# Two hybrid layers: gated convolution, attention, feed-forward and per-layer input gating

A Trainium2 kernel in raw Bass, and a series of changes to it. Each change is traced through the code, then its result is given.

The kernel keeps the residual stream in `xs`, eight feature tiles of 128 partitions by 256 tokens, and runs `DEPTH` = 2 layers over it. The sync engine streams weight chunks into `w_raw`; the scalar engine rounds them into `w_hi`, the vector engine forms the remainder `w_lo`, and the tensor engine multiplies in three products per tile, `strip` by `strip`, into four rotating PSUM banks. The scalar engine applies the activations, roots and high halves, the vector engine the products, normalisations and low halves, and the GpSimd engine sums convolution taps and squares and loads the attention bias. All order between engines comes from counting semaphores such as `strip_done`, `bank_read`, `uhi_ready` and `ple_added`, whose wait values are computed from the layer and tile indices. A last normalisation of `xs` gives the output, which the sync engine stores.

## The inputs

The reference program's inputs, by name, type and shape:

~~~text
x: float32 [1, 256, 1024]
p: float32 [2, 1, 256, 256]
rel_table: float32 [32, 16]
norm_mix: float32 [2, 1024]
w_in: float32 [2, 1024, 9728]
attn_sinks: float32 [2, 16]
w_attn_out: float32 [2, 1024, 1024]
conv_dw: float32 [2, 31, 1024]
conv_dw_bias: float32 [2, 1024]
conv_ln_gain: float32 [2, 1024]
conv_ln_bias: float32 [2, 1024]
w_conv_out: float32 [2, 1024, 1024]
sc_conv: float32 [2, 3, 1024]
w_sc_out: float32 [2, 1024, 1024]
w_mix_out: float32 [2, 1024, 1024]
norm_ffn: float32 [2, 1024]
w_ffn_gate: float32 [2, 1024, 2816]
w_ffn_up: float32 [2, 1024, 2816]
w_ffn_down: float32 [2, 2816, 1024]
w_ple: float32 [2, 256, 1024]
norm_ple: float32 [2, 1024]
w_ple_gate: float32 [2, 1024, 1024]
norm_final: float32 [1024]
~~~

## The kernel

This version passes the check below. Parts that the changes do not touch are left out, as marked.

~~~python
from contextlib import ExitStack
import numpy as np
import concourse.bass as bass
from concourse import mybir
F32 = mybir.dt.float32
F32R = mybir.dt.float32r
ACT = mybir.ActivationFunctionType
ALU = mybir.AluOpType
AX_X = mybir.AxisListType.X
P = 128
D_MODEL = 1024
SEQ = 256
DEPTH = 2
CHUNK = 64
N_HEADS = 16
N_KV_HEADS = 4
HEAD_DIM = 64
CONV_WIDTH = 31
SC_WIDTH = 3
FFN_HIDDEN = 2816
PLE_DIM = 256
N_BUCKETS = 32
MAX_DISTANCE = 128
EPS = 1e-6
NEG_INF = -1e30
DT = D_MODEL // P
FT = FFN_HIDDEN // P
PT = PLE_DIM // P
QT = N_HEADS * HEAD_DIM // P
KT = N_KV_HEADS * HEAD_DIM // P
TB = SEQ // P
CPAD = CONV_WIDTH - 1
SPAD = SC_WIDTH - 1
BPC = 16
RING = 4
RAW_RING = 2
BANKS = 4
FA = 12
FB = FT - FA
SECTIONS = [("cglu", 2 * DT, DT), ("qkv", 2 * KT + QT, DT), ("sc", 3 * DT, DT), ("attn_out", 2 * DT, DT),
# ... lines 41 to 49 left out
STRIPS, CHUNKS = _s, _b // BPC
assert CHUNKS % RING == 0 and STRIPS % BANKS == 0
USES = STRIPS // BANKS
G_MIX, G_FFN, G_PLE, CONV_B, LN_G, LN_B = (DT * i for i in range(6))
SC_W = 6 * DT
CONV_W = SC_W + SC_WIDTH * DT
G_NEXT = CONV_W + CONV_WIDTH * DT
NPRM = G_NEXT + DT
UNITS = 2
REL = 2 * SEQ // 2 + CHUNK
KEYS = P + CHUNK
POOL_CONV = (0, 3, 4, 5, 6)
EARLY_CONV = (1, 2)
LATE_CONV = (7,)
POOL_ADDS = CONV_WIDTH - 1
POOL_STEPS = len(POOL_CONV) * POOL_ADDS
PRODUCTS = len(POOL_CONV) * CONV_WIDTH
PROD_RING = 4
CGLU_TAPS, QKV_TAPS, ATTN_TAPS = 5, 5, 4
CGLU_PRODUCTS, QKV_PRODUCTS, SC_PRODUCTS = 4, 4, 6
# ... lines 70 to 82 left out
CGLU_DONE, DVE_TAPS = _tap_order()
EARLY_TAPS = CONV_WIDTH * len(EARLY_CONV)
MEAN_AT, VAR_AT = 3, 6
AMID = 3
PLE_AHEAD = 3
def build(nc, x, p, wstream, prm, gain, sink_rows, table, onehot, ident, out):
    ctx = ExitStack()
    with ctx:
        def sb(name, shape, dt=F32):
            return ctx.enter_context(nc.sbuf_tensor(name, shape, dt))
        def sem(name):
            return ctx.enter_context(nc.semaphore(name))
        psum = [ctx.enter_context(nc.psum_tensor(f"bank{i}", [P, 512], F32)) for i in range(8)]
# ... lines 96 to 98 left out
        xs = sb("xs", [P, DT, SEQ])
        h_hi = sb("h_hi", [P, DT, SEQ], F32R)
        h_lo = sb("h_lo", [P, DT, SEQ], F32R)
        act_hi = sb("act_hi", [P, 2 * DT, SEQ], F32R)
        act_lo = sb("act_lo", [P, 2 * DT, SEQ], F32R)
        hf = sb("hf", [P, 4, SEQ])
        sq = sb("sq", [P, 2, SEQ])
        sqsum = sb("sqsum", [P, SEQ])
        rstd = sb("rstd", [P, SEQ])
        rstd_tok = sb("rstd_tok", [P, TB])
        y = xs[:, :, :].rearrange("p a b -> p (a b)").rearrange("p (b h f) -> p b h f", b=TB, h=2)
        gated = sb("gated", [P, 2, SEQ])
        prod = sb("prod", [P, 2, SEQ])
        part = hf[:, 2:4, :]
        ple_gates = [gated[:, 0, :], gated[:, 1, :], prod[:, 0, :], prod[:, 1, :]]
        cv = sb("cv", [P, DT, CPAD + SEQ])
        pacc = sb("pacc", [P, SEQ])
        cprod = sb("cprod", [P, PROD_RING, SEQ])
        cacc = {1: psum[5][:, 0:SEQ], 2: psum[5][:, SEQ:2 * SEQ], 7: psum[5][:, 0:SEQ]}
        mu = sb("mu", [P, SEQ])
        sq_last = [mu[:, :], sq[:, 1, :]]
        z = sb("z", [P, 2, SPAD + SEQ])
        zacc = sb("zacc", [P, 2, SEQ])
        qm = sb("qm", [P, DT, SEQ])
        kk = sb("kk", [P, KT, SEQ])
        vv = part
        v_tok = sb("v_tok", [P, TB, KT * P])
        bias = sb("bias", [P, N_HEADS, KEYS])
        probs = sb("probs", [P, 2, 2, P + SEQ])
        probs_t = sb("probs_t", [P, 2, P + SEQ])
        smx = sb("smx", [P, 2, TB, 2])
        snm = sb("snm", [P, 2, TB, 2])
        ssk = sb("ssk", [P, 2, TB, 2])
        ssum = sb("ssum", [P, 2, TB, 2])
# ... lines 133 to 145 left out
        rel_dram = nc.dram_tensor("rel_bias_by_distance", (N_HEADS, REL), F32, kind="Internal").ap()
        rel_rows = nc.dram_tensor("rel_bias_rows", (N_HEADS, P, REL), F32, kind="Internal").ap()
# ... lines 148 to 210 left out
        cvar_done = sem("cvar_done")
        cstd_ready = sem("cstd_ready")
        crstd_ready = sem("crstd_ready")
        cz_ready = sem("cz_ready")
        csilu_ready = sem("csilu_ready")
        conv_hi = sem("conv_hi")
        conv_lo = sem("conv_lo")
        mix_added = sem("mix_added")
        mix_ready = sem("mix_ready")
        mix_hi = sem("mix_hi")
        mix_lo = sem("mix_lo")
        ffn_hi = sem("ffn_hi")
        ffn_lo = sem("ffn_lo")
        p_hi = sem("p_hi")
        p_lo = sem("p_lo")
        ple_prod = sem("ple_prod")
        ple_added = sem("ple_added")
        xg_ready = sem("xg_ready")
        xt_done = sem("xt_done")
        out_act = sem("out_act")
        out_dve = sem("out_dve")
        out_stored = sem("out_stored")
        def wait_strip(eng, L, s):
            eng.wait_ge(strip_done, L * STRIPS + s + 1)
        def wait_read(eng, L, s, bank):
            eng.wait_ge(bank_read[bank], L * USES + s // BANKS + 2)
        def f32(ap):
            return ap.bitcast(F32)
        block = ctx.enter_context(nc.Block())
        @block.sync
        def _(sp):
            for k in range(2):
                sp.dma_start(xs[:, k * DT // 2:(k + 1) * DT // 2, :], x[:, k * DT // 2:(k + 1) * DT // 2, :]).then_inc(x_in[k], 16)
            half = BPC * P // 2
            sp.dma_start(w_raw[:, 0, 0:half], wstream[0][:, 0:half]).then_inc(half_loaded, 16)
            sp.dma_start(w_raw[:, 0, half:], wstream[0][:, half:]).then_inc(raw_loaded[0], 16)
            sp.dma_start(w_raw[:, 1, :], wstream[1]).then_inc(raw_loaded[1], 16)
            sp.dma_start(prms[:, :, :], prm).then_inc(prm_in, 16)
            with sp.Fori(1, DEPTH * CHUNKS // RAW_RING) as i:
                for j in range(RAW_RING):
                    sp.wait_ge(lo_ready, i * RAW_RING + j - RAW_RING + 1)
                    sp.dma_start(w_raw[:, j, :], wstream[i * RAW_RING + j]).then_inc(raw_loaded[j], 16)
            for b in range(TB):
                for h in range(2):
                    sp.wait_ge(out_dve if h else out_act, b + 1)
                    sp.dma_start(out[b, :, h * 512:(h + 1) * 512], y[:, b, h, :]).then_inc(out_stored, 16)
            sp.wait_ge(out_stored, 4 * 16)
        @block.tensor
        def _(pe):
            def mm3(bank, blk, hi, lo, first, last):
                slot, col = blk // BPC % RING, blk % BPC * P
                o = psum[bank][:, 0:SEQ]
                wh, wl = w_hi[:, slot, col:col + P], w_lo[:, slot, col:col + P]
                nc.tensor.matmul(o, wh, hi, start=first, stop=False, skip_group_check=True)
                nc.tensor.matmul(o, wh, lo, start=False, stop=False, skip_group_check=True)
                return nc.tensor.matmul(o, wl, hi, start=False, stop=last, skip_group_check=True)
            def strip(L, s, blk, src, ktiles, ds=0, dc=0, ready=None, amid=None, half=False):
                hi, lo, t0 = src
                bank = s % BANKS
                pe.wait_ge(bank_read[bank], L * USES + ds + s // BANKS + 1)
                for k in range(ktiles):
                    if half and k == 0:
                        pe.wait_ge(half_low, 1)
                    elif (blk + k) % BPC == 0 or k == 0:
                        pe.wait_ge(lo_ready, L * CHUNKS + dc + (blk + k) // BPC + 1)
                    if ready is not None:
                        ready(k)
                    if amid is not None and k == AMID:
                        amid()
                    mm = mm3(bank, blk + k, hi[:, t0 + k, :], lo[:, t0 + k, :], k == 0, k == ktiles - 1)
                mm.then_inc(strip_done, 1)
            def strip_quad(L, s, blk, n):
                for k in range(DT):
                    for part in range(2):
                        pe.wait_ge(hlo_ready if part else hhi_ready, (L * 3 + n) * DT + k + 1)
                        for e in range(4):
                            if k == part == 0:
                                pe.wait_ge(bank_read[(s + e) % BANKS], L * USES + (s + e) // BANKS + 1)
                            if k == part == 0 and e % 2 == 0:
                                pe.wait_ge(lo_ready, L * CHUNKS + blk // BPC + e // 2 + 1)
                            o = psum[(s + e) % BANKS][:, 0:SEQ]
                            slot, col = (blk + e * DT) // BPC % RING, (blk + e * DT + k) % BPC * P
                            wh, wl = w_hi[:, slot, col:col + P], w_lo[:, slot, col:col + P]
                            if part == 0:
                                nc.tensor.matmul(o, wh, h_hi[:, k, :], start=k == 0, stop=False, skip_group_check=True)
                                nc.tensor.matmul(o, wl, h_hi[:, k, :], start=False, stop=False, skip_group_check=True)
                            else:
                                mm = nc.tensor.matmul(o, wh, h_lo[:, k, :], start=False, stop=k == DT - 1,
                                                      skip_group_check=True)
                            if part and k == DT - 1:
                                mm.then_inc(strip_done, 1)
            h_src = (h_hi, h_lo, 0)
            u_src = (act_hi, act_lo, 0)
            def unscaled_ready(uq):
                return lambda k: pe.wait_ge(ulo_ready, uq * DT + k + 1)
            def scaled_ready(q):
                return lambda k: pe.wait_ge(hlo_ready, q * DT + k + 1)
            def mean_square(q):
                pe.wait_ge(sqsum_ready, q + 1)
                nc.tensor.matmul(psum[4][:, 0:SEQ], ones[:, :], sqsum[:, :], start=True, stop=False)
                for e in range(2):
                    pe.wait_ge(sq_ready, 2 * q + e + 1)
                    mm = nc.tensor.matmul(psum[4][:, 0:SEQ], ones[:, :], sq_last[e], start=False, stop=e == 1)
                mm.then_inc(ms_ready, 1)
            pe.wait_ge(tab_in, 32)
            nc.tensor.matmul(psum[5][0:N_HEADS, 0:REL], tab[:, :], hot, start=True, stop=True).then_inc(rel_made, 1)
            pe.wait_ge(consts_set, 1)
            pe.wait_ge(idt_in, 16)
            strip(0, 0, 0, u_src, DT, ready=unscaled_ready(0), half=True)
            for L in range(DEPTH):
# ... lines 321 to 326 left out
                def v_transpose():
                    for b in range(TB):
                        for t in range(KT):
                            if b == 0:
                                wait_read(pe, L, S0["qkv"] + KT + t, (S0["qkv"] + KT + t) % BANKS)
                            mm = nc.tensor.transpose(psum[6][:, b * KT * P + t * P:b * KT * P + (t + 1) * P],
                                                     vv[:, t, b * P:(b + 1) * P], idt[:, :])
                    mm.then_inc(vt_done, 1)
                def scores(t):
                    s = S0["qkv"] + 2 * KT + t
                    wait_read(pe, L, s, s % BANKS)
                    for e in range(2):
# ... lines 339 to 343 left out
                        nc.tensor.matmul(psum[4 + e][:, P:P + KEYS], qm[rows, t, P:SEQ], kk[rows, t // 4, CHUNK:SEQ],
                                         start=True, stop=True).then_inc(s_done, 1)
                def probs_transpose(t):
                    for e in range(2):
# ... lines 348 to 376 left out
                def branch(name, i, src, ready, js=range(RING)):
                    for j in js:
                        s, blk = S0[name] + 2 * j, BPC * (C0[name] + j)
                        strip(L, s, blk, h_src, DT, ds=2 * i, dc=RING * i)
                        strip(L, s + 1, blk + DT, src, DT, ds=2 * i, dc=RING * i,
                              ready=ready if j == 0 else None)
                def tiles_ready(sm, base):
                    return lambda k: pe.wait_ge(sm, base + k + 1)
                with pe.Fori(0, 2) as i:
                    branch("attn_out", i, (act_hi, act_lo, 0), tiles_ready(attn_lo, L * QT))
                sc_src = (act_hi, act_lo, DT)
                branch("sc_out", 0, sc_src, tiles_ready(sc_lo, L * DT), js=range(MEAN_AT))
                pe.wait_ge(csum_step, L * 2 * (DT - 1) + DT - 1)
                nc.tensor.matmul(psum[4][:, 0:SEQ], ones[:, :], sqsum[:, :], start=True, stop=True).then_inc(cmean_done, 1)
                branch("sc_out", 0, sc_src, None, js=range(MEAN_AT, VAR_AT))
                pe.wait_ge(csum_step, L * 2 * (DT - 1) + 2 * (DT - 1))
                nc.tensor.matmul(psum[4][:, 0:SEQ], ones[:, :], sqsum[:, :], start=True, stop=True).then_inc(cvar_done, 1)
                branch("sc_out", 0, sc_src, None, js=range(VAR_AT, DT))
                with pe.Fori(0, 2) as i:
                    branch("conv_out", i, (act_hi, act_lo, 0), tiles_ready(conv_lo, L * DT))
                def plain(name, n, ktiles, src, ready):
                    for m in range(n):
                        strip(L, S0[name] + m, BPC * C0[name] + m * ktiles, src, ktiles, ready=ready if m == 0 else None)
                plain("mix_out", DT, DT, (act_hi, act_lo, DT), tiles_ready(mix_lo, L * DT))
                def ffn_chunk(name, j, ds=0, dc=0, ready=None):
                    s, blk = S0[name] + 2 * j, BPC * (C0[name] + j)
                    strip(L, s, blk, h_src, DT, ds=ds, dc=dc, ready=ready)
                    strip(L, s + 1, blk + DT, h_src, DT, ds=ds, dc=dc)
# ... lines 405 to 422 left out
                for m in range(DT):
                    if m == PLE_AHEAD:
                        mean_square(L * 3 + 2)
                    strip(L, S0["ple"] + m, BPC * C0["ple"] + m * PT, (act_hi, act_lo, FA), PT)
                strip_quad(L, S0["ple_gate"], BPC * C0["ple_gate"], 2)
                for m in range(4, DT):
                    strip(L, S0["ple_gate"] + m, BPC * C0["ple_gate"] + DT * m, h_src, DT)
                if L < DEPTH - 1:
                    strip(L, STRIPS, BPC * CHUNKS, u_src, DT, ready=unscaled_ready(L * 2 + 2))
            def transpose_x(t):
                pe.wait_ge(xg_ready, t + 1)
                for b in range(TB):
                    mm = nc.tensor.transpose(psum[4 + 2 * b + t // 4][:, t % 4 * P:(t % 4 + 1) * P],
                                             qm[:, t, b * P:(b + 1) * P], idt[:, :])
                mm.then_inc(xt_done, 1)
            for t in range(DT - 1):
                transpose_x(t)
            wait_read(pe, DEPTH - 1, S0["ple_gate"] + 4, 0)
            pe.wait_ge(sqsum_ready, 3 * DEPTH + 1)
            pe.wait_ge(sq_ready, 6 * DEPTH + 2)
            for b in range(TB):
                rows = slice(b * P, (b + 1) * P)
                nc.tensor.matmul(psum[0][:, b:b + 1], sqsum[:, rows], ones[:, 0:1], start=True, stop=False)
                nc.tensor.matmul(psum[0][:, b:b + 1], sq_last[0][:, rows], ones[:, 0:1], start=False, stop=False)
                mm = nc.tensor.matmul(psum[0][:, b:b + 1], sq_last[1][:, rows], ones[:, 0:1], start=False, stop=True)
            mm.then_inc(ms_ready, 1)
            transpose_x(DT - 1)
        @block.scalar
        def _(act):
            act.dma_start(gain0[:, :], gain).then_inc(gain_in, 16)
            act.dma_start(tab[:, :], table).then_inc(tab_in, 16)
            act.dma_start(hot, onehot).then_inc(tab_in, 16)
            act.dma_start(idt[:, :], ident).then_inc(idt_in, 16)
            act.dma_start(sinks[:, :, :], sink_rows).then_inc(sinks_in, 16)
            def copy(o, i, **kw):
                return nc.scalar.activation(o, i, ACT.Identity, **kw)
            def round_chunk(L, n, after=None, dc=0, dn=0):
                act.wait_ge(raw_loaded[n % RAW_RING],
                            (L * (CHUNKS // RAW_RING) + dn // RAW_RING + n // RAW_RING + 1) * 16 if isinstance(dn, int)
                            else (L * (CHUNKS // RAW_RING) + dn + n // RAW_RING + 1) * 16)
                if after is not None:
                    act.wait_ge(strip_done, L * STRIPS + after)
                copy(w_hi[:, n % RING, :], w_raw[:, n % RAW_RING, :]).then_inc(hi_ready, 1)
            def load_root_table():
                nc.scalar.activation(unused[:, :], eps[:, :], ACT.Sqrt)
            def square_last(ready, before=None):
                if before is None:
                    load_root_table()
                for e in range(2):
                    ready(DT - 2 + e)
                    if before is not None:
                        before(DT - 2 + e)
                    nc.scalar.activation(sq_last[e], xs[:, DT - 2 + e, :], ACT.Square).then_inc(sq_ready, 1)
            def root(q):
                act.wait_ge(ms_ready, q + 1)
                nc.scalar.activation(rstd[:, :], psum[4][:, 0:SEQ], ACT.Sqrt, bias=eps[:, :]).then_inc(std_ready, 1)
            def round_h(q):
                for t in range(DT):
                    act.wait_ge(hf_ready, q * DT + t + 1)
                    copy(h_hi[:, t, :], hf[:, t % 4, :]).then_inc(hhi_ready, 1)
            act.wait_ge(consts_set, 2)
            load_root_table()
            act.wait_ge(gain_in, 16)
            for t in range(DT):
                if t % (DT // 2) == 0:
                    act.wait_ge(x_in[t // (DT // 2)], 16)
                copy(act_hi[:, t, :], xs[:, t, :], scale=gain0[:, t:t + 1]).then_inc(uhi_ready, 1)
            act.wait_ge(rel_made, 1)
            copy(rel_bias, psum[5][0:N_HEADS, 0:REL]).then_inc(rel_copied, 1)
            for k in range(2):
                half = slice(k * BPC * P // 2, (k + 1) * BPC * P // 2)
                act.wait_ge(raw_loaded[0] if k else half_loaded, 16)
                copy(w_hi[:, 0, half], w_raw[:, 0, half]).then_inc(hi_ready if k else half_ready, 1)
            for k in range(2):
                half = slice(k * DT // 2, (k + 1) * DT // 2)
# ... lines 498 to 501 left out
            for L in range(DEPTH):
                def after_chunk(c, i=0):
                    if c + RING >= CHUNKS:
                        if L < DEPTH - 1:
                            round_chunk(L, c + RING, AFTER[c])
                    elif isinstance(i, int):
                        round_chunk(L, c + RING, AFTER[c])
                    else:
                        round_chunk(L, c + RING, 2 * RING * i + AFTER[c], dn=(RING // RAW_RING) * i)
                def activate(u, s, func, partner, ds=0):
                    bank = s % BANKS
                    act.wait_ge(strip_done, L * STRIPS + 4 * ds + s + 1)
                    if partner is not None:
                        act.wait_ge(bank_read[partner % BANKS], L * USES + ds + partner // BANKS + 2)
                    nc.scalar.activation(gated[:, u % 2, :], psum[bank][:, 0:SEQ], func).then_inc(bank_read[bank], 1)
                made = [0]
                def added(n):
                    b, k = divmod(n, CONV_WIDTH)
                    return L * POOL_STEPS + b * POOL_ADDS + max(k, 1)
# ... lines 521 to 532 left out
                def raw_activate(u, s, func):
                    wait_read(act, L, s, s % BANKS)
                    nc.scalar.activation(gated[:, u % 2, :], gated[:, u % 2, :], func).then_inc(gate_done, 1)
# ... lines 536 to 570 left out
                def copy_probs(t):
                    for e in range(2):
                        act.wait_ge(pt_done, L * 2 * QT + 2 * t + e + 1)
                        if t > 0:
                            act.wait_ge(pv_done, L * QT + t)
                        copy(probs_t[:, e, :], psum[6 + e][:, 0:P + SEQ]).then_inc(pt_copied, 1)
                def round_attn(t):
                    act.wait_ge(pv_done, L * QT + t + 1)
                    copy(act_hi[:, t, :], psum[6][:, 0:SEQ]).then_inc(attn_hi, 1)
                def round_sc(t):
                    g = S0["sc"] + 3 * t + 2
                    wait_read(act, L, g, g % BANKS)
                    copy(act_hi[:, DT + t, :], prod[:, t % 2, :]).then_inc(sc_hi, 1)
# ... lines 584 to 601 left out
                def branch_gates(name, u0, j, partner, chunk=True):
                    activate(u0 + j, S0[name] + 2 * j, ACT.Sigmoid, partner)
                    if chunk:
                        after_chunk(C0[name] + j - 1)
                def dev_squares(t):
                    act.wait_ge(dev_ready, L * DT + t + 1)
                    if t >= 2:
                        act.wait_ge(csum_step, L * 2 * (DT - 1) + DT - 1 + max(1, t - 2))
                    nc.scalar.activation(sq[:, t % 2, :], cv[:, t, CPAD:], ACT.Square).then_inc(csq_ready, 1)
                def conv_silu(t):
                    act.wait_ge(cz_ready, L * DT + t + 1)
                    nc.scalar.activation(cv[:, t, CPAD:], cv[:, t, CPAD:], ACT.Silu,
                                         scale=prms[:, L, LN_G + t:LN_G + t + 1],
                                         bias=prms[:, L, LN_B + t:LN_B + t + 1]).then_inc(csilu_ready, 1)
                def round_conv(t):
                    act.wait_ge(csilu_ready, L * DT + t + 1)
                    copy(act_hi[:, t, :], cv[:, t, CPAD:]).then_inc(conv_hi, 1)
# ... lines 619 to 647 left out
                def strip_added(name):
                    return lambda t: wait_read(act, L, S0[name] + t, (S0[name] + t) % BANKS)
                def unscaled_high(t, col):
                    copy(act_hi[:, t, :], xs[:, t, :], scale=prms[:, L, col + t:col + t + 1]).then_inc(uhi_ready, 1)
# ... lines 652 to 667 left out
                for j in range(UNITS):
                    s = S0["ffn_a"] + 2 * j + 1
                    wait_read(act, L, s, s % BANKS)
                    act.nop(nofuse=True)
                    copy(act_hi[:, j, :], prod[:, j % 2, :]).then_inc(ffn_hi, 1)
                    if j > 0:
                        after_chunk(C0["ffn_a"] + j - 1)
                def ffn_unit(name, f0, j, i=0, chunk=True):
                    ds = i * 2
                    s = S0[name] + 2 * j
                    activate(5 * DT + f0 + j, s, ACT.Silu, s - 3, ds=ds)
                    if chunk:
                        after_chunk(C0[name] + j - 1, i)
                    bank = (s + 1) % BANKS
                    act.wait_ge(bank_read[bank], L * USES + ds + (s + 1) // BANKS + 2)
                    act.nop(nofuse=True)
                    copy(act_hi[:, j + i * RING, :], prod[:, j % 2, :]).then_inc(ffn_hi, 1)
                for j in range(UNITS, RING):
                    ffn_unit("ffn_a", 0, j)
# ... lines 687 to 696 left out
                act.wait_ge(p_loaded, (L + 1) * 16)
                copy(act_hi[:, FA:FA + PT, :], p_in[:, :, :]).then_inc(p_hi, 1)
                for c in range(-1, DT * FB // BPC - 1):
                    after_chunk(C0["down_b"] + c)
                square_last(strip_added("down_b"))
                for t in range(DT):
                    s = S0["ple"] + t
                    wait_strip(act, L, s)
                    copy(qm[:, t, :], psum[s % BANKS][:, 0:SEQ]).then_inc(bank_read[s % BANKS], 1)
                    if t == PLE_AHEAD - 1:
                        root(L * 3 + 2)
                round_h(L * 3 + 2)
                after_chunk(C0["down_b"] + DT * FB // BPC - 1)
                after_chunk(C0["ple"])
                def next_high(t):
                    if L < DEPTH - 1:
                        unscaled_high(t, G_NEXT)
                    else:
                        copy(qm[:, t, :], xs[:, t, :], scale=prms[:, L, G_NEXT + t:G_NEXT + t + 1]).then_inc(xg_ready, 1)
                for t in range(DT):
                    s = S0["ple_gate"] + t
                    wait_strip(act, L, s)
                    if t >= 4:
                        act.wait_ge(ple_prod, L * DT + t - 3)
                    nc.scalar.activation(ple_gates[t % 4], psum[s % BANKS][:, 0:SEQ], ACT.Sigmoid
                                         ).then_inc(bank_read[s % BANKS], 1)
                    if t % 2 == 0 and t > 0:
                        for u in (t - 2, t - 1):
                            act.wait_ge(ple_added, L * DT + u + 1)
                            next_high(u)
                    if t == 3:
                        after_chunk(C0["ple_gate"])
                square_last(lambda t: act.wait_ge(ple_added, L * DT + t + 1), before=next_high)
                for c in (1, 2):
                    after_chunk(C0["ple_gate"] + c)
                load_root_table()
            act.wait_ge(ms_ready, 3 * DEPTH + 1)
            nc.scalar.activation(rstd_tok[:, :], psum[0][:, 0:TB], ACT.Sqrt, bias=eps[:, :]).then_inc(std_ready, 1)
            act.wait_ge(rstd_ready, 3 * DEPTH + 1)
            act.wait_ge(xt_done, DT)
            for b in range(TB):
                copy(y[:, b, 0, :], psum[4 + 2 * b][:, :], scale=rstd_tok[:, b:b + 1]).then_inc(out_act, 1)
        @block.vector
        def _(dve):
            for b in range(BANKS):
                nc.vector.memset(psum[b][:, 0:1], 0.0).then_inc(bank_read[b], 1)
            nc.vector.memset(ones[:, :], 1.0 / D_MODEL).then_inc(consts_set, 1)
            nc.vector.memset(eps[:, :], EPS).then_inc(consts_set, 1)
            nc.vector.memset(cv[:, :, 0:CPAD], 0.0)
            nc.vector.memset(z[:, :, 0:SPAD], 0.0)
            nc.vector.memset(probs[:, :, :, P:P + CHUNK], 0.0).then_inc(dve_set, 1)
            def low_chunk(L, n, after=None, dn=0):
                dve.wait_ge(hi_ready, L * CHUNKS + dn + n + 1)
                if after is not None:
                    dve.wait_ge(strip_done, L * STRIPS + after)
                nc.vector.tensor_tensor(w_lo[:, n % RING, :], w_raw[:, n % RAW_RING, :], f32(w_hi[:, n % RING, :]),
                                        ALU.subtract).then_inc(lo_ready, 1)
            def low(o, value, hi, sm):
                nc.vector.tensor_tensor(o, value, f32(hi), ALU.subtract).then_inc(sm, 1)
            def inverse(q):
                dve.wait_ge(std_ready, q + 1)
                nc.vector.reciprocal(rstd[:, :], rstd[:, :]).then_inc(rstd_ready, 1)
                dve.wait_ge(rstd_ready, q + 1)
            def norm(q, L, col):
                inverse(q)
                normalise_tiles(q, L, col)
            def normalise_tiles(q, L, col, tiles=range(DT)):
                def split(t):
                    dve.wait_ge(hhi_ready, q * DT + t + 1)
                    low(h_lo[:, t, :], hf[:, t % 4, :], h_hi[:, t, :], hlo_ready)
                for t in tiles:
# ... lines 768 to 771 left out
                    nc.vector.scalar_tensor_tensor(out=hf[:, t % 4, :], in0=xs[:, t, :], in1=rstd[:, :],
                                                   scalar=prms[:, L, col + t:col + t + 1],
                                                   op0=ALU.mult, op1=ALU.mult).then_inc(hf_ready, 1)
                    if t == DT - 1:
                        split(DT - 2)
                        split(DT - 1)
            def unscaled_low(uq, t, g):
                dve.wait_ge(uhi_ready, uq * DT + t + 1)
                nc.vector.scalar_tensor_tensor(out=act_lo[:, t, :], in0=xs[:, t, :], scalar=g, in1=f32(act_hi[:, t, :]),
                                               op0=ALU.mult, op1=ALU.subtract).then_inc(ulo_ready, 1)
            dve.wait_ge(gain_in, 16)
            for t in range(DT):
# ... lines 784 to 801 left out
            for L in range(DEPTH):
                def raw_gate(u, s):
                    wait_strip(dve, L, s)
                    nc.vector.tensor_tensor(gated[:, u % 2, :], psum[s % BANKS][:, 0:SEQ], rstd[:, :],
                                            ALU.mult).then_inc(bank_read[s % BANKS], 1)
                def raw_product(o, u, s, n):
                    dve.wait_ge(gate_done, L * 2 * UNITS + n + 1)
                    nc.vector.tensor_tensor(gated[:, u % 2, :], gated[:, u % 2, :], rstd[:, :],
                                            ALU.mult).then_inc(gate_scaled, 1)
                    dve.wait_ge(gate_scaled, L * 2 * UNITS + n + 1)
                    wait_strip(dve, L, s)
                    nc.vector.tensor_tensor(o, psum[s % BANKS][:, 0:SEQ], gated[:, u % 2, :],
                                            ALU.mult).then_inc(bank_read[s % BANKS], 1)
# ... lines 815 to 822 left out
                def after_chunk(c, i=0):
                    if c + RING >= CHUNKS:
                        if L < DEPTH - 1:
                            low_chunk(L, c + RING, AFTER[c])
                    elif isinstance(i, int):
                        low_chunk(L, c + RING, AFTER[c])
                    else:
                        low_chunk(L, c + RING, 2 * RING * i + AFTER[c], dn=RING * i)
                def gate_product(o, u, s, ds=0):
                    dve.wait_ge(strip_done, L * STRIPS + 4 * ds + s + 1)
                    dve.wait_ge(bank_read[(s - 1) % BANKS], L * USES + ds + (s - 1) // BANKS + 2)
                    nc.vector.tensor_tensor(o, psum[s % BANKS][:, 0:SEQ], gated[:, u % 2, :],
                                            ALU.mult).then_inc(bank_read[s % BANKS], 1)
                at = [0]
                def tap_count(t, k):
                    return L * len(DVE_TAPS) + DVE_TAPS.index((t, k)) + 1
# ... lines 839 to 882 left out
                def denominators(t):
                    r = t % 2
                    dve.wait_ge(exp_done, L * 2 * QT + 2 * t + 2)
                    nc.vector.tensor_tensor(srec[:, r, :, :], sden[:, r, :, :], ssum[:, r, :, :], ALU.add).then_inc(den_ready, 1)
                    dve.wait_ge(den_ready, L * QT + t + 1)
                    nc.vector.reciprocal(smx[:, r, :, :], srec[:, r, :, :]).then_inc(rec_ready, 1)
# ... lines 889 to 897 left out
                def low_attn(t):
                    dve.wait_ge(attn_hi, L * QT + t + 1)
                    low(act_lo[:, t, :], psum[6][:, 0:SEQ], act_hi[:, t, :], attn_lo)
                def zstep(t, k):
                    return (L * DT + t) * SC_WIDTH + k + 1
# ... lines 903 to 915 left out
                def low_sc(t):
                    dve.wait_ge(sc_hi, L * DT + t + 1)
                    low(act_lo[:, DT + t, :], prod[:, t % 2, :], act_hi[:, DT + t, :], sc_lo)
# ... lines 919 to 985 left out
                def add_strip(name, t):
                    s = S0[name] + t
                    wait_strip(dve, L, s)
                    nc.vector.tensor_tensor(xs[:, t, :], psum[s % BANKS][:, 0:SEQ], xs[:, t, :],
                                            ALU.add).then_inc(bank_read[s % BANKS], 1)
                def ffn_gain(t):
                    return prms[:, L, G_FFN + t:G_FFN + t + 1]
# ... lines 993 to 1054 left out
                def next_gain(t):
                    return prms[:, L, G_NEXT + t:G_NEXT + t + 1]
                for t in range(DT):
                    s = S0["ple_gate"] + t
                    wait_read(dve, L, s, s % BANKS)
                    nc.vector.tensor_tensor(qm[:, t, :], qm[:, t, :], ple_gates[t % 4], ALU.mult).then_inc(ple_prod, 1)
                    if t % 2 or t == DT - 2:
                        for u in (t - 1, t) if t < DT - 2 else (t,):
                            dve.wait_ge(ple_prod, L * DT + u + 1)
                            nc.vector.tensor_tensor(xs[:, u, :], xs[:, u, :], qm[:, u, :], ALU.add).then_inc(ple_added, 1)
                    if t % 2 and t > 1 and L < DEPTH - 1:
                        for u in (t - 3, t - 2):
                            unscaled_low(L * 2 + 2, u, next_gain(u))
                    if t == DT - 1:
                        if L < DEPTH - 1:
                            for u in (t - 1, t):
                                unscaled_low(L * 2 + 2, u, next_gain(u))
                    if t == 3:
                        after_chunk(C0["ple_gate"])
                for c in (1, 2):
                    after_chunk(C0["ple_gate"] + c)
            dve.wait_ge(std_ready, 3 * DEPTH + 1)
            nc.vector.reciprocal(rstd_tok[:, :], rstd_tok[:, :]).then_inc(rstd_ready, 1)
            dve.wait_ge(rstd_ready, 3 * DEPTH + 1)
            dve.wait_ge(xt_done, DT)
            for b in range(TB):
                nc.vector.tensor_scalar(y[:, b, 1, :], psum[5 + 2 * b][:, :], rstd_tok[:, b:b + 1], None,
                                        ALU.mult).then_inc(out_dve, 1)
        @block.gpsimd
        def _(pool):
            def sum_squares(q, ready):
                base = (q - 1) * (2 * DT - 6)
                for t in range(DT - 2):
                    ready(t)
                    if t > 0:
                        pool.wait_ge(sqsum_step, base + 2 * t - 1)
                    o = sq[:, 0, :] if t else sqsum[:, :]
                    nc.gpsimd.tensor_tensor(o, xs[:, t, :], xs[:, t, :], ALU.mult).then_inc(sqsum_step, 1)
                    if t > 0:
                        pool.wait_ge(sqsum_step, base + 2 * t)
                        nc.gpsimd.tensor_tensor(sqsum[:, :], sqsum[:, :], sq[:, 0, :], ALU.add
                                                ).then_inc(sqsum_step if t < DT - 3 else sqsum_ready, 1)
            pool.wait_ge(rel_copied, 1)
            pool.dma_start(rel_dram, rel_bias).then_inc(rel_stored, 16)
# ... lines 1099 to 1101 left out
            skewed = bass.AP(tensor=rel_rows.tensor, offset=P - 1, ap=[[REL - 1, P], [P * REL, N_HEADS], [1, KEYS]])
            def load_bias():
                pool.wait_ge(rel_stored, 32)
                pool.dma_start(bias[:, :, :], skewed).then_inc(bias_in, 16)
            def mask_bias():
                pool.wait_ge(bias_in, 16)
                nc.gpsimd.memset(bias[0:CHUNK, :, P:KEYS], NEG_INF).then_inc(bias_ready, 1)
                pool.wait_ge(bias_ready, 1)
                nc.gpsimd.memset(bias[CHUNK:P, :, 0:CHUNK], NEG_INF).then_inc(bias_ready, 1)
                pool.wait_ge(bias_ready, 2)
            pool.wait_ge(dve_set, 1)
            for L in range(DEPTH):
                for b, t in enumerate(POOL_CONV):
                    for k in range(1, CONV_WIDTH):
                        n = b * CONV_WIDTH + k
                        if L == b == 0 and k == CONV_WIDTH // 2:
                            load_bias()
                        pool.wait_ge(prod_ready, L * PRODUCTS + n + 1)
                        if n > 1:
                            pool.wait_ge(pool_step, L * POOL_STEPS + b * POOL_ADDS + k - 1)
                        a = cprod[:, (n - 1) % PROD_RING, :] if k == 1 else pacc[:, :]
                        o = pacc[:, :] if k < POOL_ADDS else cv[:, t, CPAD:]
                        nc.gpsimd.tensor_tensor(o, a, cprod[:, n % PROD_RING, :], ALU.add).then_inc(pool_step, 1)
                    if L == b == 0:
                        mask_bias()
                pool.wait_ge(pool_step, (L + 1) * POOL_STEPS)
                for n, t in enumerate(POOL_CONV[1:] + EARLY_CONV + LATE_CONV):
                    if t == EARLY_CONV[0]:
                        pool.wait_ge(conv_step, L * len(DVE_TAPS) + EARLY_TAPS)
                    if t == LATE_CONV[0]:
                        pool.wait_ge(conv_step, (L + 1) * len(DVE_TAPS))
                    if n:
                        pool.wait_ge(csum_step, L * 2 * (DT - 1) + n)
                    a = sqsum[:, :] if n else cv[:, POOL_CONV[0], CPAD:]
                    nc.gpsimd.tensor_tensor(sqsum[:, :], a, cv[:, t, CPAD:], ALU.add).then_inc(csum_step, 1)
                for t in range(DT):
                    if t >= 1:
# ... lines 1139 to 1141 left out
                        a = sq[:, 0, :] if t == 1 else sqsum[:, :]
                        nc.gpsimd.tensor_tensor(sqsum[:, :], a, sq[:, t % 2, :], ALU.add).then_inc(csum_step, 1)
                s = S0["sc"] + 3 * DT - 1
                wait_read(pool, L, s, s % BANKS)
                pool.nop(nofuse=True)
                pool.dma_start(p_in[:, :, :], p[:, L, :, :]).then_inc(p_loaded, 16)
                def strip_added(name):
                    return lambda t: wait_read(pool, L, S0[name] + t, (S0[name] + t) % BANKS)
                sum_squares(L * 3 + 1, strip_added("mix_out"))
                sum_squares(L * 3 + 2, strip_added("down_b"))
                sum_squares(L * 3 + 3, lambda t: pool.wait_ge(ple_added, L * DT + t + 1))
def _bucket_one_hot():
    rel = np.arange(REL) - (P - 1) - CHUNK
    half, exact = N_BUCKETS // 2, N_BUCKETS // 4
    n = np.abs(rel)
    far = exact + (np.log(np.maximum(n, 1).astype(np.float32) / np.float32(exact))
                   / np.float32(np.log(MAX_DISTANCE / exact)) * np.float32(half - exact)).astype(np.int32)
    bucket = np.where(rel > 0, half, 0) + np.where(n < exact, n, np.minimum(far, half - 1))
    return (np.arange(N_BUCKETS)[:, None] == bucket[None, :]).astype(np.float32)
def _head_order():
    group = N_HEADS // N_KV_HEADS
    return [group * (2 * (t // group) + e) + t % group for t in range(QT) for e in range(2)]
def _feature_order():
    return np.concatenate([np.arange(h * HEAD_DIM, (h + 1) * HEAD_DIM) for h in _head_order()])
# ... lines 1166 to 1172 left out
        def cols(mat, m):
            arr, o = mat
            return arr[l][:, o + m * P:o + (m + 1) * P]
        def rows(name):
            return (a[name], 0)
# ... lines 1178 to 1198 left out
def _tiles(v):
    return np.moveaxis(v.reshape(v.shape[:-1] + (-1, P)), -1, 0)
# ... lines 1201 to 1209 left out
def kernel(**inputs):
# ... lines 1211 to 1224 left out
        "onehot": _bucket_one_hot(),
        "ident": np.eye(P, dtype=np.float32),
    }
    nc = bacc.Bacc("TRN2", target_bir_lowering=False, num_devices=1)
    args = []
    for name in arrays:
        arrays[name] = np.ascontiguousarray(arrays[name])
        args.append(nc.dram_tensor(f"in_{name}", arrays[name].shape, mybir.dt.from_np(arrays[name].dtype),
                                   kind="ExternalInput").ap())
    args.append(nc.dram_tensor("out_y", (TB, P, D_MODEL), F32, kind="ExternalOutput").ap())
    build(nc, *args)
    r = run_bass_kernel_spmd(nc, [{f"in_{name}": v for name, v in arrays.items()}], core_ids=[0])
    y = r.results[0]["out_y"]
    return np.ascontiguousarray(y).reshape(1, SEQ, D_MODEL)
~~~

## The check

Each version is built for the chip and then run in the instruction-level simulator with its race detector on. The run must end, and the outputs must be finite and agree with the reference within bounds. A version can fail by a data race (a PSUM bank conflict among them), a semaphore race, a deadlock, NaN or inf, wrong values, a read of memory that it has not written, or a refusal by the build. The simulator fills memory that was never written with NaN and refuses most reads of bytes that still belong to an earlier tile.

## Change 1, to the kernel above

~~~diff
--- before.py
+++ after.py
@@ -225,10 +225,7 @@
         p_lo = sem("p_lo")
         ple_prod = sem("ple_prod")
         ple_added = sem("ple_added")
-        xg_ready = sem("xg_ready")
-        xt_done = sem("xt_done")
-        out_act = sem("out_act")
-        out_dve = sem("out_dve")
+        out_ready = sem("out_ready")
         out_stored = sem("out_stored")
         def wait_strip(eng, L, s):
             eng.wait_ge(strip_done, L * STRIPS + s + 1)
@@ -250,10 +247,9 @@
                 for j in range(RAW_RING):
                     sp.wait_ge(lo_ready, i * RAW_RING + j - RAW_RING + 1)
                     sp.dma_start(w_raw[:, j, :], wstream[i * RAW_RING + j]).then_inc(raw_loaded[j], 16)
-            for b in range(TB):
-                for h in range(2):
-                    sp.wait_ge(out_dve if h else out_act, b + 1)
-                    sp.dma_start(out[b, :, h * 512:(h + 1) * 512], y[:, b, h, :]).then_inc(out_stored, 16)
+            for k in range(4):
+                sp.wait_ge(out_ready, 2 * k + 2)
+                sp.dma_start(out[:, 2 * k:2 * k + 2, :], xs[:, 2 * k:2 * k + 2, :]).then_inc(out_stored, 16)
             sp.wait_ge(out_stored, 4 * 16)
         @block.tensor
         def _(pe):
@@ -429,24 +425,7 @@
                     strip(L, S0["ple_gate"] + m, BPC * C0["ple_gate"] + DT * m, h_src, DT)
                 if L < DEPTH - 1:
                     strip(L, STRIPS, BPC * CHUNKS, u_src, DT, ready=unscaled_ready(L * 2 + 2))
-            def transpose_x(t):
-                pe.wait_ge(xg_ready, t + 1)
-                for b in range(TB):
-                    mm = nc.tensor.transpose(psum[4 + 2 * b + t // 4][:, t % 4 * P:(t % 4 + 1) * P],
-                                             qm[:, t, b * P:(b + 1) * P], idt[:, :])
-                mm.then_inc(xt_done, 1)
-            for t in range(DT - 1):
-                transpose_x(t)
-            wait_read(pe, DEPTH - 1, S0["ple_gate"] + 4, 0)
-            pe.wait_ge(sqsum_ready, 3 * DEPTH + 1)
-            pe.wait_ge(sq_ready, 6 * DEPTH + 2)
-            for b in range(TB):
-                rows = slice(b * P, (b + 1) * P)
-                nc.tensor.matmul(psum[0][:, b:b + 1], sqsum[:, rows], ones[:, 0:1], start=True, stop=False)
-                nc.tensor.matmul(psum[0][:, b:b + 1], sq_last[0][:, rows], ones[:, 0:1], start=False, stop=False)
-                mm = nc.tensor.matmul(psum[0][:, b:b + 1], sq_last[1][:, rows], ones[:, 0:1], start=False, stop=True)
-            mm.then_inc(ms_ready, 1)
-            transpose_x(DT - 1)
+            mean_square(3 * DEPTH)
         @block.scalar
         def _(act):
             act.dma_start(gain0[:, :], gain).then_inc(gain_in, 16)
@@ -708,11 +687,6 @@
                 round_h(L * 3 + 2)
                 after_chunk(C0["down_b"] + DT * FB // BPC - 1)
                 after_chunk(C0["ple"])
-                def next_high(t):
-                    if L < DEPTH - 1:
-                        unscaled_high(t, G_NEXT)
-                    else:
-                        copy(qm[:, t, :], xs[:, t, :], scale=prms[:, L, G_NEXT + t:G_NEXT + t + 1]).then_inc(xg_ready, 1)
                 for t in range(DT):
                     s = S0["ple_gate"] + t
                     wait_strip(act, L, s)
@@ -723,19 +697,17 @@
                     if t % 2 == 0 and t > 0:
                         for u in (t - 2, t - 1):
                             act.wait_ge(ple_added, L * DT + u + 1)
-                            next_high(u)
+                            unscaled_high(u, G_NEXT)
                     if t == 3:
                         after_chunk(C0["ple_gate"])
+                def next_high(t):
+                    if L < DEPTH - 1:
+                        unscaled_high(t, G_NEXT)
                 square_last(lambda t: act.wait_ge(ple_added, L * DT + t + 1), before=next_high)
                 for c in (1, 2):
                     after_chunk(C0["ple_gate"] + c)
                 load_root_table()
-            act.wait_ge(ms_ready, 3 * DEPTH + 1)
-            nc.scalar.activation(rstd_tok[:, :], psum[0][:, 0:TB], ACT.Sqrt, bias=eps[:, :]).then_inc(std_ready, 1)
-            act.wait_ge(rstd_ready, 3 * DEPTH + 1)
-            act.wait_ge(xt_done, DT)
-            for b in range(TB):
-                copy(y[:, b, 0, :], psum[4 + 2 * b][:, :], scale=rstd_tok[:, b:b + 1]).then_inc(out_act, 1)
+            root(3 * DEPTH)
         @block.vector
         def _(dve):
             for b in range(BANKS):
@@ -1062,7 +1034,7 @@
                         for u in (t - 1, t) if t < DT - 2 else (t,):
                             dve.wait_ge(ple_prod, L * DT + u + 1)
                             nc.vector.tensor_tensor(xs[:, u, :], xs[:, u, :], qm[:, u, :], ALU.add).then_inc(ple_added, 1)
-                    if t % 2 and t > 1 and L < DEPTH - 1:
+                    if t % 2 and t > 1:
                         for u in (t - 3, t - 2):
                             unscaled_low(L * 2 + 2, u, next_gain(u))
                     if t == DT - 1:
@@ -1073,13 +1045,10 @@
                         after_chunk(C0["ple_gate"])
                 for c in (1, 2):
                     after_chunk(C0["ple_gate"] + c)
-            dve.wait_ge(std_ready, 3 * DEPTH + 1)
-            nc.vector.reciprocal(rstd_tok[:, :], rstd_tok[:, :]).then_inc(rstd_ready, 1)
-            dve.wait_ge(rstd_ready, 3 * DEPTH + 1)
-            dve.wait_ge(xt_done, DT)
-            for b in range(TB):
-                nc.vector.tensor_scalar(y[:, b, 1, :], psum[5 + 2 * b][:, :], rstd_tok[:, b:b + 1], None,
-                                        ALU.mult).then_inc(out_dve, 1)
+            inverse(3 * DEPTH)
+            for t in range(DT):
+                nc.vector.scalar_tensor_tensor(out=xs[:, t, :], in0=xs[:, t, :], scalar=prms[:, DEPTH - 1, G_NEXT + t:G_NEXT + t + 1], in1=rstd[:, :],
+                                               op0=ALU.mult, op1=ALU.mult).then_inc(out_ready, 1)
         @block.gpsimd
         def _(pool):
             def sum_squares(q, ready):
@@ -1231,8 +1200,8 @@
         arrays[name] = np.ascontiguousarray(arrays[name])
         args.append(nc.dram_tensor(f"in_{name}", arrays[name].shape, mybir.dt.from_np(arrays[name].dtype),
                                    kind="ExternalInput").ap())
-    args.append(nc.dram_tensor("out_y", (TB, P, D_MODEL), F32, kind="ExternalOutput").ap())
+    args.append(nc.dram_tensor("out_y", (P, DT, SEQ), F32, kind="ExternalOutput").ap())
     build(nc, *args)
     r = run_bass_kernel_spmd(nc, [{f"in_{name}": v for name, v in arrays.items()}], core_ids=[0])
     y = r.results[0]["out_y"]
-    return np.ascontiguousarray(y).reshape(1, SEQ, D_MODEL)
+    return np.ascontiguousarray(y.transpose(2, 1, 0)).reshape(1, SEQ, D_MODEL)
~~~

The change drops the closing transposes, normalises `xs` in place by feature, stores it in that layout and transposes on the host. Two things are to be checked: whether every read of `xs` by `unscaled_high`, `unscaled_low`, `square_last` and `sum_squares` is complete before the final write of each tile, and whether the last layer's `unscaled_high` and `unscaled_low` calls agree on `uhi_ready` and write only free tiles.

`inverse(3 * DEPTH)` waits for `std_ready` 7 from `root(6)`, which waits for `ms_ready` 7 from `mean_square(6)`, which waits for `sqsum_ready` 7 and `sq_ready` 13 and 14. Those counts follow the squares of tiles 0 to 5, each awaited through `sqsum_step`, and of tiles 6 and 7. The `unscaled_high` reads stand ahead of `root` and the `unscaled_low` reads ahead of `inverse`, on queues that the Trainium skill's page "PSUM — Partial Sum Buffer" calls strict FIFO. The writes also wait for `rstd_ready` 7, so all four kinds of read precede them.

In layer 1 the scalar engine calls `unscaled_high(u, G_NEXT)` at `t` = 2, 4, 6, for `u` 0 to 5; `next_high` adds nothing. The vector engine, with `uq` = 4, waits for `uhi_ready` 33 to 38 at `t` = 3, 5, 7. It adds those pairs into `xs` at `t` = 1, 3, 5, so neither engine starves the other. Between them they write tiles 0 to 5 of `act_hi` and `act_lo`, the scalar engine behind `wait_strip` on a `ple_gate` strip and the vector engine behind the `uhi_ready` counts that follow it; matmuls complete in program order and `ple_gate` reads `h_src`, so those tiles are free.

Verdict: it passes the check.

Result: the version passed the check.

## Change 2, on top of change 1

~~~diff
--- before.py
+++ after.py
@@ -105,8 +105,6 @@
         sq = sb("sq", [P, 2, SEQ])
         sqsum = sb("sqsum", [P, SEQ])
         rstd = sb("rstd", [P, SEQ])
-        rstd_tok = sb("rstd_tok", [P, TB])
-        y = xs[:, :, :].rearrange("p a b -> p (a b)").rearrange("p (b h f) -> p b h f", b=TB, h=2)
         gated = sb("gated", [P, 2, SEQ])
         prod = sb("prod", [P, 2, SEQ])
         part = hf[:, 2:4, :]
@@ -1091,8 +1089,8 @@
                         a = cprod[:, (n - 1) % PROD_RING, :] if k == 1 else pacc[:, :]
                         o = pacc[:, :] if k < POOL_ADDS else cv[:, t, CPAD:]
                         nc.gpsimd.tensor_tensor(o, a, cprod[:, n % PROD_RING, :], ALU.add).then_inc(pool_step, 1)
-                    if L == b == 0:
-                        mask_bias()
+                    if L == 0 and b < 2:
+                        (load_bias, mask_bias)[b]()
                 pool.wait_ge(pool_step, (L + 1) * POOL_STEPS)
                 for n, t in enumerate(POOL_CONV[1:] + EARLY_CONV + LATE_CONV):
                     if t == EARLY_CONV[0]:
~~~

The change removes `rstd_tok` and `y`, and replaces the `mask_bias` call after the first pool tile with `load_bias` there and `mask_bias` after the second. Two things are to be checked: whether the `bias_in` wait in `mask_bias` covers every transfer into `bias` that the kernel starts, and whether the second tile's `prod_ready` counts can be reached without the later `bias_ready` increments.

The line `if L == b == 0 and k == CONV_WIDTH // 2:` stays and calls `load_bias()` at tap 15 of the first pool tile. The new tuple calls `load_bias` again after tap 30 of that tile. Both transfers write all of `bias[:, :, :]`, and both wait only for `rel_stored` 32, which the first call has already seen. Between them the pool waits on `prod_ready` and `pool_step`, never on `bias_in`. The Trainium skill's page "DMA: Bandwidth & Descriptors" says that sharing a queue does not order two DMAs, so the second write of `bias` races with the first.

The second tile's first waits are `prod_ready` 33 and `pool_step` 30, and both stand behind the second `load_bias`, so whatever they reach, the race is already met. On a chip these two transfers carry identical bytes, so this overlap alone would do no harm. A second fault can do harm: `mask_bias` waits for `bias_in` 16 while two transfers add 32, so the second may overwrite the `NEG_INF` blocks. It comes a whole tile later on the pool.

Verdict: it fails with a data race.

Result: the version failed with a data race.

~~~text
RaceCondition: Single-core race (core 0)
WRITE(bias) without proper synchronization with prior op WRITE(bias) that updates bias_in to 16, but this WRITE only waited on bias_in >= 0. Both are SDMA packets (numbered per (queue, engine) ring, over the whole run, in the order their producers registered them): prior is packets on SWDGE queue 0 (qPoolDynamic) engines 0,1,2,3,4,5,6,7,8,9,10,11,12,13,14,15 (#2 on engine 0); current is packets on SWDGE queue 0 (qPoolDynamic) engines 0,1,2,3,4,5,6,7,8,9,10,11,12,13,14,15 (#3 on engine 0): same ring (engine 0), but no packet from #2 up to (not including) #3 carries DMB or WB, and a bit on the l [cut]
[cut]
~~~

## Change 3, on top of change 1

This one passes the check and is taken as given; later changes start from it.

~~~diff
--- before.py
+++ after.py
@@ -105,8 +105,6 @@
         sq = sb("sq", [P, 2, SEQ])
         sqsum = sb("sqsum", [P, SEQ])
         rstd = sb("rstd", [P, SEQ])
-        rstd_tok = sb("rstd_tok", [P, TB])
-        y = xs[:, :, :].rearrange("p a b -> p (a b)").rearrange("p (b h f) -> p b h f", b=TB, h=2)
         gated = sb("gated", [P, 2, SEQ])
         prod = sb("prod", [P, 2, SEQ])
         part = hf[:, 2:4, :]
~~~

## Change 4, on top of change 3

~~~diff
--- before.py
+++ after.py
@@ -1032,7 +1032,7 @@
                         for u in (t - 1, t) if t < DT - 2 else (t,):
                             dve.wait_ge(ple_prod, L * DT + u + 1)
                             nc.vector.tensor_tensor(xs[:, u, :], xs[:, u, :], qm[:, u, :], ALU.add).then_inc(ple_added, 1)
-                    if t % 2 and t > 1:
+                    if t % 2 and t > 1 and L < DEPTH - 1:
                         for u in (t - 3, t - 2):
                             unscaled_low(L * 2 + 2, u, next_gain(u))
                     if t == DT - 1:
~~~

The change restricts the vector engine's `unscaled_low` calls for the first six tiles to layers before the last, while the scalar engine's `unscaled_high` calls stay. Two things are to be checked: whether every wait on `uhi_ready` and `ulo_ready` still matches the increments made, and whether the last layer's `unscaled_high` reads of `xs` are ordered before the final in-place writes without `unscaled_low` between them.

In the `ple_gate` loop of layer 1 the scalar engine still raises `uhi_ready` six times, at `t` = 2, 4, 6. The waiter in `unscaled_low` would ask for 33 to 38 with `uq` = 4, but the new guard skips those calls, and tiles 6 and 7 were already under `if L < DEPTH - 1:`. In layer 0 all eight calls remain, with waits 17 to 24. `ulo_ready` loses its counts 33 to 38; their waiter, `unscaled_ready(L * 2 + 2)`, belongs to a closing strip issued only when `L < DEPTH - 1`. Waits test for at least a count, so the surplus on `uhi_ready` blocks nothing.

The six `unscaled_high` reads of `xs` stand on the scalar queue ahead of `square_last` and `root(3 * DEPTH)`. The Trainium skill's page "PSUM — Partial Sum Buffer" calls that queue strict FIFO. `square_last` raises `sq_ready` to 14, `mean_square(6)` waits for it and raises `ms_ready` to 7, and `root` then raises `std_ready` to 7. `inverse` waits for that count, then for `rstd_ready` 7, before the first in-place write. This chain never passes through `unscaled_low`, so the reads stay ahead of the writes.

Verdict: it passes the check.

Result: the version passed the check.
